# A change to a kernel

A Trainium2 kernel in Tile for eight cores. Each change is traced through the code before it is run; then its result is given, and at the end why.

## The inputs

From the reference program:

~~~python
D_MODEL = 1024
BATCH = 1
SEQ = 256
DEPTH = 2
CTX_LEN = 256
GRID_W = 64
EPS = 1e-6
NEG = -1e30
LB_FLOOR = 1e-30
ML_HEADS = 4
ML_HD = 96
ML_W = ML_HEADS * ML_HD
ML_CHUNK = 64
M_INIT = -1e30
HG_HEADS = 4
HG_DV = 64
HG_DK = 128
HG_W = HG_HEADS * HG_DV
HG_FW = HG_HEADS * HG_DK
HG_CHUNK = 32
DA_HEADS = 4
DA_HD = 48
DA_VD = 2 * DA_HD
DA_W = DA_HEADS * DA_VD
Q_BLOCK = 128
ROPE_BASE = 10000.0
D_MIX = ML_W + HG_W + DA_W
D_FF = ((8 * D_MODEL + 3 * 256 - 1) // (3 * 256)) * 256
IN_SIZES = (ML_W, ML_W, ML_W, ML_W, 2 * ML_HEADS, 2 * ML_HEADS,
            HG_FW, 2 * HG_FW, HG_W, HG_W,
            2 * DA_HEADS * DA_HD, 2 * DA_HEADS * DA_HD, DA_W)
D_IN = sum(IN_SIZES)
kernel_name = 'hybrid_mlstm_hgrn2_diffattn_dit_block'
_drawn_inputs = setup_float32
def setup_float32(seed: int = 0) -> dict:
    key = jax.random.key(0)
    ks = jax.random.split(key, 24)
    f32 = jnp.float32
    L = DEPTH
    D = D_MODEL
    def nrm(k, shape, s):
        return s * jax.random.normal(k, shape, f32)
    return {
        'x': nrm(ks[0], (BATCH, SEQ, D), 1.0),
        'c': nrm(ks[1], (BATCH, D), 1.0),
        'ctx': nrm(ks[2], (BATCH, CTX_LEN, D), 1.0),
        'c_ctx': nrm(ks[3], (D,), 1.0),
        'w_ada': nrm(ks[4], (L, D, 6 * D), 0.5 * D ** -0.5),
        'b_ada': nrm(ks[5], (L, 6 * D), 0.02),
        'g_pre_mix': 1.0 + nrm(ks[6], (L, D), 0.1),
        'g_post_mix': 1.0 + nrm(ks[7], (L, D), 0.1),
        'g_pre_ffn': 1.0 + nrm(ks[8], (L, D), 0.1),
        'g_post_ffn': 1.0 + nrm(ks[9], (L, D), 0.1),
        'w_in': nrm(ks[10], (L, D, D_IN), D ** -0.5),
        'b_in': nrm(ks[11], (L, D_IN), 0.02),
        'w_out': nrm(ks[12], (L, D_MIX, D), D_MIX ** -0.5),
        'ml_f_bias': jnp.linspace(3.0, 6.0, 2 * ML_HEADS, dtype=f32)[None] + nrm(ks[13], (L, 2 * ML_HEADS), 0.1),
        'ml_norm': 1.0 + nrm(ks[14], (L, ML_W), 0.1),
        'hg_lb': nrm(ks[15], (L, 2 * HG_FW), 1.0),
        'hg_norm': 1.0 + nrm(ks[16], (L, HG_W), 0.1),
        'da_lambda': nrm(ks[17], (L, 4, DA_HD), 0.1),
        'da_norm': 1.0 + nrm(ks[18], (L, DA_VD), 0.1),
        'w_ffn_gate': nrm(ks[19], (L, D, D_FF), D ** -0.5),
        'w_ffn_up': nrm(ks[20], (L, D, D_FF), D ** -0.5),
        'w_ffn_down': nrm(ks[21], (L, D_FF, D), D_FF ** -0.5),
    }
def setup_float32(seed=0):
    import zlib
    import numpy as np
    out = dict(_drawn_inputs(seed))
    spreads = {}
    factors = {}
    for name, (base, spread) in spreads.items():
        noise = np.random.default_rng([zlib.crc32(name.encode()), seed]).standard_normal(out[name].shape)
        drawn = base * np.exp(spread * noise) if base else spread * noise
        out[name] = jnp.asarray(drawn.astype(out[name].dtype))
    for name, factor in factors.items():
        out[name] = (out[name] * factor).astype(out[name].dtype)
    return out
def setup_inputs():
    return {k: jnp.asarray(v).astype(jnp.bfloat16) for k, v in setup_float32(0).items()}
~~~

## The kernel

This version passes the check below. Parts that the changes do not touch are left out, as marked.

~~~python
import math
import numpy as np
import ml_dtypes
import concourse.bass as bass
import concourse.tile as tile
from concourse import mybir
from concourse.kernels.custom_comms.mesh import (
    tile_mesh_allgather_device,
    tile_mesh_alltoall_device,
)
BF = mybir.dt.bfloat16
F32 = mybir.dt.float32
I8 = mybir.dt.int8
A = mybir.AluOpType
AF = mybir.ActivationFunctionType
AX = mybir.AxisListType
GROUPS = [list(range(8))]
EPS = 1e-6
NEG = -1e30
EXP_SET = "natural_log_exp_and_others"
SILU_SET = "silu_and_others"
CLAMP = -43.0
# ... lines 23 to 31 left out
T_MV, T_G, T_HI, T_DV = 0, 96, 100, 164
# ... lines 33 to 41 left out
def _consts():
# ... lines 43 to 79 left out
    return dict(
        ident=np.eye(128).astype(bf), tri=tri.astype(bf), lev=lev.astype(bf), masks=masks.astype(bf),
        rope=rope_g, perm=perm.astype(bf), half=half_mask,
    )
def kernel(tc, ins, outs):
    nc = tc.nc
    V, S, G, PE, SP = nc.vector, nc.scalar, nc.gpsimd, nc.tensor, nc.sync
# ... lines 87 to 91 left out
    v_g = v_pid // 4
# ... lines 93 to 95 left out
    ds = bass.ds
# ... lines 97 to 103 left out
    ):
        cnt = [0]
        def T(shape, dt=F32, name=None):
            cnt[0] += 1
            nm = (name or "t") + str(cnt[0])
            return pers.tile(shape, dt, name=nm, tag=nm)
        def W(shape, dt, tag, bufs=None):
            cnt[0] += 1
            kw = {} if bufs is None else {"bufs": bufs}
            return work.tile(shape, dt, name=tag + str(cnt[0]), tag=tag, **kw)
        def PB(pool, shape, dt=F32):
            cnt[0] += 1
            return pool.tile(shape, dt, name="ps" + str(cnt[0]), tag=pool.name)
# ... lines 117 to 127 left out
        S.dma_start(out=crow[0:8, :], in_=ins["c"][0].rearrange("(k p) -> k p", p=128))
        S.dma_start(out=crow[8:16, :], in_=ins["c_ctx"].rearrange("(k p) -> k p", p=128))
        ident = T([128, 128], BF, "ident")
        S.dma_start(out=ident[:], in_=nc.inline_tensor(K["ident"], name="c_ident")[:])
        rows = T([128, 128], BF, "rows")
        R_ADA = 64
        S.dma_start(out=rows[R_ADA:R_ADA + 12, :], in_=ins["b_ada"].rearrange("l (j p) -> (l j) p", p=128))
# ... lines 135 to 142 left out
        def warm(lhsT, n, rhs=None):
            ps = PS([128, 512])
            r = ident[:].unsqueeze(1).to_broadcast([128, 4, 128]) if rhs is None else rhs
            for _ in range(n):
                PE.matmul(ps[:, 0:r.free_size()], lhsT=lhsT, rhs=r, start=True, stop=True)
# ... lines 148 to 180 left out
        wout, wg, wu, wd = [], [], [], []
        def load_wout(l, after=None):
            w = ins["w_out"][l]
            wout.append(pers.tile([128, 4, 2, 1024], BF, name="wout%d" % l, tag="wout"))
# ... lines 185 to 193 left out
        def load_ffn(l, after=None):
            ffn = pers.tile([128, 2 * 8 * 352 + 3 * 1024], BF, name="ffn%d" % l, tag="ffn")
# ... lines 196 to 208 left out
        V.tensor_scalar(out=cv[:], in0=p_c[:], scalar1=CLAMP * 2, scalar2=None, op0=A.max)
        ce = T([128, 16], F32, "ce")
        S.activation(out=ce[:], in_=cv[:], func=AF.Exp, scale=-1.0)
        V.tensor_scalar(out=ce[:], in0=ce[:], scalar1=1.0, scalar2=None, op0=A.add)
        V.reciprocal(out=ce[:], in_=ce[:])
        sc = T([128, 2, 8], BF, "sc")
        V.tensor_tensor(out=sc[:].rearrange("p a k -> p (a k)"), in0=p_c[:], in1=ce[:], op=A.mult)
# ... lines 216 to 218 left out
        V.tensor_copy(out=cols[:], in_=p_rows[:])
        eps_t = T([128, 1], F32, "eps")
# ... lines 221 to 223 left out
        def ada(l, then=None):
# ... lines 225 to 239 left out
            a1, gg1, a2, gg2 = (T([128, 8, 2], F32, "am") for _ in range(4))
# ... lines 241 to 282 left out
        hT0 = T([128, 8, 4, 128], BF, "hT0")
        for k in range(8):
# ... lines 285 to 287 left out
            for sec in range(2):
                src = pt[:, 2 * sec:2 * sec + 2, :].rearrange("p a t -> p (a t)")
                dst = hT0[:, k, 2 * sec:2 * sec + 2, :].rearrange("p a t -> p (a t)")
                if (k + sec) % 2 == 0:
                    V.tensor_scalar(out=dst, in0=src, scalar1=mod0["a1"][:, k, sec:sec + 1],
                                    scalar2=mod0["s1"][:, k, sec:sec + 1], op0=A.mult, op1=A.add)
                else:
                    S.activation(out=dst, in_=src, func=AF.Identity,
                                 scale=mod0["a1"][:, k, sec:sec + 1], bias=mod0["s1"][:, k, sec:sec + 1])
        ones_bf = T([128, 128], BF, "ones")
# ... lines 298 to 303 left out
        V.tensor_scalar(out=neg_i[:], in0=ident[:], scalar1=-1.0, scalar2=None, op0=A.mult)
# ... lines 305 to 307 left out
        for l in range(2):
            for c, o, x, n in ((BM, 0, 4, 96), (BH, O_HQ, 3, 128), (BV, O_HI, 2, 64), (BD, O_DQ, 3, 96)):
                src = brow_all[:, l, o:o + 4 * x * n].rearrange("a (x h n) -> a x h n", x=x, h=4)
# ... lines 311 to 328 left out
        for l in range(2):
            for i, (o, n) in enumerate(((BM + 96, 96), (BD + 96, 96), (BM, 96), (BH, 128), (BD, 96))):
                PE.matmul(p_b[0:n, l, i:i + 1], lhsT=brow[:, l, o:o + n], rhs=ones_bf[0:1, 0:1], start=True, stop=True)
        bcols = T([128, 2, 5], F32, "bcols")
        V.tensor_copy(out=bcols[:], in_=p_b[:])
# ... lines 334 to 340 left out
        def small_rows():
            for l in range(2):
                G.dma_start(out=lbrow[0:1, l], in_=ins["hg_lb"][l].rearrange("(d h p) -> h d p", d=2, h=4)[ds(g_h, 1)])
            G.dma_start(out=grow[0:1, :, 0:96], in_=ins["ml_norm"][:, ds(g_h * 96, 96)].unsqueeze(0))
            G.dma_start(out=grow[0:1, :, 96:160], in_=ins["hg_norm"][:, ds(g_h * 64, 64)].unsqueeze(0))
            G.dma_start(out=grow[0:1, :, 160:256], in_=ins["da_norm"][:, :].unsqueeze(0))
            G.dma_start(out=lrow[:], in_=ins["da_lambda"][:, :, :].unsqueeze(0))
            p_gn = PT([128, 512], F32)
            PE.matmul(p_gn[:], lhsT=ones_bf[0:1, :], rhs=grow[:].rearrange("a l c -> a (l c)"), start=True, stop=True)
# ... lines 350 to 356 left out
            S.activation(out=lsum[:], in_=lsum[:], func=AF.Exp)
            lam_r = T([1, 2], F32, "lamr")
            V.tensor_tensor(out=lam_r[:], in0=lsum[:, 0:4:2], in1=lsum[:, 1:4:2], op=A.subtract)
            for l in range(2):
                V.tensor_scalar(out=lam_r[:, l:l + 1], in0=lam_r[:, l:l + 1], scalar1=lam_init[l], scalar2=None, op0=A.add)
            p_l = PT([128, 2], F32)
            PE.matmul(p_l[:], lhsT=ones_f[0:1, :], rhs=lam_r[:], start=True, stop=True)
# ... lines 364 to 368 left out
        def lower_bounds():
            p = PT([128, 256], F32)
            PE.matmul(p[:], lhsT=ones_bf[0:1, :], rhs=lbrow[:, 1].rearrange("a d c -> a (d c)"), start=True, stop=False)
            PE.matmul(p[:], lhsT=neg_row[:], rhs=lbrow[:, 0].rearrange("a d c -> a (d c)"), start=False, stop=True)
# ... lines 373 to 377 left out
            S.activation(out=e[:], in_=e[:], func=AF.Exp, scale=-1.0)
            S.activation(out=e[:], in_=e[:], func=AF.Ln, bias=1.0)
            V.scalar_tensor_tensor(out=o[:, 0], in0=d[:], scalar=0.0, in1=e[:], op0=A.min, op1=A.subtract)
            S.activation(out=o[:, 0], in_=o[:, 0], func=AF.Exp)
            V.tensor_scalar(out=o[:, 0], in0=o[:, 0], scalar1=1e-30, scalar2=None, op0=A.max)
            V.scalar_tensor_tensor(out=o[:, 1], in0=d[:], scalar=0.0, in1=e[:], op0=A.max, op1=A.add)
            V.tensor_scalar(out=o[:, 1], in0=o[:, 1], scalar1=-1.0, scalar2=LN_S, op0=A.mult, op1=A.add)
            v = o[:].rearrange("p x (d c) -> p x d c", d=2)
            return v[:, 0], v[:, 1]
        ysends = [T([128, 8, 2, 32], BF, "ysend"), T([128, 8, 2, 32], BF, "ysend")]
        for t in ysends:
            G.memset(t[:], 0.0)
        lbs = {}
# ... lines 391 to 397 stand in the diff
            bcol = lambda i, n=96: bcols[0:n, l, i:i + 1]
            flat = lambda ap: ap.rearrange("p a t -> p (a t)")
            def proj(pool, c, n, mov, nt):
                ps = PB(pool, [128, 512])
                for k in range(8):
                    PE.matmul(ps[0:n, 0:nt], lhsT=w[:, k, c:c + n], rhs=mov(k), start=(k == 0), stop=(k == 7))
                return ps
            mov_all = lambda k: flat(hT[:, k])
            mov_own = lambda k: flat(hT[:, k, 1:1 + ns, :])
            tm = W([128, 4, 260], BF, "tm", 1)
            gsel = W([128, 4, 4], F32, "gsel", 1)
            u, E_ = W([128, 4, 2, 128], F32, "q0", 1)[:], W([128, 4, 2, 128], F32, "q1", 1)[:]
# ... lines 410 to 418 left out
            mmf = lambda o, lh, r, st, sp: PE.matmul(o, lhsT=lh, rhs=r, start=st, stop=sp)
            def rope_raw(ps, bias, n):
                raw = W([96, 512], BF, "draw")
                S.activation(out=raw[:, 0:n], in_=ps[0:96, 0:n], func=AF.Identity, bias=bias)
                return raw
            def roped(raw, n, m, r0, dst):
                pr = PB(p_hg, [128, 256])
                PE.matmul(pr[0:96, 0:m], lhsT=perm[:], rhs=raw[:, 0:m], start=True, stop=True)
# ... lines 427 to 430 left out
                V.tensor_tensor(out=dst[:, 0:m], in0=ta[:, 0:m], in1=tb[:, 0:m], op=A.add)
                if m < n:
                    G.tensor_copy(out=dst[:, m:n], in_=raw[:, m:n])
            def p_t(a):
                ps = PB(p_att, [128, 260])
                for k in range(8):
                    PE.matmul(ps[:], lhsT=hT[:, k, a, :], rhs=w[:, k, C_T:C_T + 260], start=(k == 0), stop=False)
                PE.matmul(ps[:, T_G + 2:T_G + 4], lhsT=ones_bf[0:1, :], rhs=frow[:, l, :], start=False, stop=False)
                PE.matmul(ps[:], lhsT=ones_bf[0:1, :], rhs=trow[:, l, :], start=False, stop=True)
                V.tensor_copy(out=gsel[:, a, :], in_=ps[:, T_G:T_G + 4])
                S.activation(out=tm[:, a, :], in_=ps[:], func=AF.Copy)
            lfh = W([128, 2, 2, 4], BF, "lfh", 1)
            def log_forget():
# ... lines 444 to 447 left out
                S.activation(out=t1[:], in_=t1[:], func=AF.Exp, scale=-1.0)
                S.activation(out=t1[:], in_=t1[:], func=AF.Ln, bias=1.0)
# ... lines 450 to 452 left out
            def p_f(b):
                ps = PB(p_hg, [128, 2, 256])
                for q in range(2):
                    a = 2 * b + q
                    for k in range(8):
                        PE.matmul(ps[:, q, :], lhsT=hT[:, k, a, :], rhs=w[:, k, C_F:C_F + 256], start=(k == 0), stop=False)
                    PE.matmul(ps[:, q, :], lhsT=ones_bf[0:1, :], rhs=brow[:, l, BH + 128:BH + 384], start=False, stop=True)
                V.tensor_scalar(out=u[:, 2 * b:2 * b + 2].rearrange("p a d c -> p (a d c)"), in0=ps[:].rearrange("p a c -> p (a c)"),
                                scalar1=-80.0, scalar2=None, op0=A.max)
            bown = W([128, 2, 2], F32, "bown", 1)
            dgs = []
            def cum_forget():
                pb = PB(p_sm, [128, 2, 4])
                for x in range(2):
                    la = lfh[:, x, 0, :]
                    mmf(pb[:, 0, :], tri[:, 2, :], la, x == 0, False)
                    mmf(pb[:, 0, 2:3], ones_bf[:], la[:, 3:4], False, False)
                    mmf(pb[:, 0, 0:2], ones_bf[:], la[:, 3:4].to_broadcast([128, 2]), False, False)
                    mmf(pb[:, 0, 0:2], ones_bf[:], la[:, 2:3].to_broadcast([128, 2]), False, False)
                    mmf(pb[:, 0, 1:2], ones_bf[:], la[:, 0:1], False, x == 1)
                for x in range(2):
                    lb_ = lfh[:, x, 1, :]
                    mmf(pb[:, 1, :], tri[:, 3, :], lb_, x == 0, False)
                    mmf(pb[:, 1, 3:4], ones_bf[:], lb_[:, 2:3], False, False)
                    mmf(pb[:, 1, 1:2], ones_bf[:], lb_[:, 2:3], False, False)
                    mmf(pb[:, 1, 1:2], ones_bf[:], lb_[:, 3:4], False, x == 1)
                gg = W([128, 2, 4], F32, "gg", 1)
                V.tensor_tensor(out=gg[:], in0=gsel[:, :, 0:2].rearrange("p a d -> p d a"), in1=pb[:], op=A.subtract)
                V.tensor_copy(out=bown[:, :, 0:ns], in_=pb[:, :, 1:1 + ns])
                for d in range(2):
                    dg = W([128, 4, 128], F32, "pm")
                    V.tensor_tensor(out=dg[:], in0=ident_f[:].unsqueeze(1).to_broadcast([128, 4, 128]),
                                    in1=gg[:, d, :].unsqueeze(2).to_broadcast([128, 4, 128]), op=A.mult)
                    dgs.append(dg)
            def p_g2():
                for d in range(2):
                    pg = PB(p_g, [128, 512])
                    PE.matmul(pg[:], lhsT=ones_f[:], rhs=flat(dgs[d][:]), start=True, stop=True)
                    Gm.append(pg)
            half = lambda q: (lambda k: flat(hT[:, k, 2 * q:2 * q + 2, :]))
            raws = {}
            def p_mk(q):
                ps = proj(p_att, C_MK, 96, half(q), 256)
                S.activation(out=mk[:, 256 * q:256 * q + 256], in_=ps[0:96, 0:256], func=AF.Identity, bias=bcol(0))
            def p_mq():
                ps = proj(p_att, C_MQ, 96, mov_own, on)
                V.tensor_scalar(out=flat(mq[:, 0:ns]), in0=ps[0:96, 0:on], scalar1=bcol(2), scalar2=96.0 ** -0.5, op0=A.add, op1=A.mult)
            def p_dk(q):
                ps = proj(p_att, C_DK, 96, half(q), 256)
                if q == 0:
                    raws["k"] = rope_raw(ps, bcol(1), 256)
                else:
                    S.activation(out=dk[:, 256:512], in_=ps[0:96, 0:256], func=AF.Identity, bias=bcol(1))
            def p_hq():
                ps = proj(p_att, C_HQ, 128, mov_own, on)
                S.activation(out=hq, in_=ps[:, 0:on], func=AF.Identity, bias=bcol(3, 128))
            def p_dq():
                ps = proj(p_att, C_DQ, 96, mov_own, on)
                raws["q"] = rope_raw(ps, bcol(4), on)
            def rope_k():
                roped(raws["k"], 256, 256, 0, dk)
            def rope_q():
                roped(raws["q"], on, 128, 128, dq)
            def p_og():
                pog = PB(p_att, [128, 2, 160])
                for i in range(ns):
                    for k in range(8):
                        PE.matmul(pog[:, i, :], lhsT=hT[:, k, 1 + i, :], rhs=w[:, k, C_OG:C_OG + 160], start=(k == 0), stop=False)
                    PE.matmul(pog[:, i, :], lhsT=ones_bf[0:1, :], rhs=orow[:, l, :], start=False, stop=True)
                V.tensor_scalar(out=og[:, 0:ns], in0=pog[:, 0:ns], scalar1=CLAMP, scalar2=None, op0=A.max)
                S.activation(out=gt[:, 0:ns, 96:160], in_=pog[:, 0:ns, 96:160], func=AF.Copy)
            hq = W([128, 256], F32, "hq", 1)[:, 0:on]
            if l == 0:
                with tc.manual_schedule(engines={mybir.EngineType.PE}):
                    p_t(0), p_t(1), p_t(2), p_t(3), log_forget()
                    p_f(0), p_f(1), cum_forget()
# ... lines 529 to 543 stand in the diff
            for j in range(2):
                V.tensor_scalar(out=dqj[:, j, 0:on], in0=dq[:, 0:on], scalar1=hmask[:, j:j + 1], scalar2=None, op0=A.mult)
            hqe = W([128, 256], F32, "ta")[:, 0:on]
            V.tensor_scalar(out=hqe, in0=hq, scalar1=CLAMP, scalar2=None, op0=A.max)
            S.activation(out=hqe, in_=hqe, func=AF.Exp, scale=-1.0)
            S.activation(out=hqe, in_=hqe, func=AF.Ln, bias=1.0)
            S.activation(out=hqe, in_=hqe, func=AF.Exp, scale=-1.0)
            V.tensor_tensor(out=flat(qs[:, 0:ns]), in0=hq, in1=hqe, op=A.mult)
            if after_projections is not None:
                after_projections()
# ... lines 554 to 556 left out
            def out_part(i, x, po):
                lo, hi = PARTS[x]
                jk = W([128, 96], BF, "jk")
                S.activation(out=jk[:, 0:hi - lo], in_=po, func=AF.Square, scale=(hi - lo) ** -0.5, accum_out=ss[:, i, x:x + 1])
                V.tensor_copy(out=ocat[:, i, lo:hi], in_=po)
            def weighted_av(i, x, terms, v0, dv):
                pt = PB(p_att, [128, 4, 128])
                lo = min(t[1] for t in terms)
                for j in range(lo, 4):
                    use = [t for t in terms if t[1] <= j <= t[2]]
                    for n_, (av, _, _, dgm) in enumerate(use):
# ... lines 568 to 573 stand in the diff
                out_part(i, x, po[:])
            Mx = W([128, 2, 2], F32, "Mx", 1)
            nMx = W([128, 2, 2], F32, "nMx", 1)
            emt = W([128, 2, 2], F32, "emt", 1)
            den = W([128, 2, 2], F32, "den", 1)
            tmpx = W([128, 2], F32, "tmpx", 1)
            dmc = {}
            if ns == 2:
                for d in range(2):
                    dmc[d] = W([128, 128], F32, "dmc", 2)
                    V.tensor_tensor_reduce(out=dmc[d][:], in0=Gm[d][:, 256:384], in1=mm[:, d, :], scale=1.0, scalar=-3e38,
                                           op0=A.add, op1=A.max, accum_out=Mx[:, d, 1:2])
                V.reduce_max(out=tmpx[:, 0:1], in_=Gm[0][:, 384:512], axis=AX.X)
                V.tensor_tensor(out=Mx[:, 0, 1:2], in0=Mx[:, 0, 1:2], in1=tmpx[:, 0:1], op=A.max)
            for d in range(2):
                V.tensor_tensor(out=Gm[d][:, 128:256], in0=Gm[d][:, 128:256], in1=mm[:, d, :], op=A.add)
# ... lines 590 to 592 left out
            S.activation(out=emt[:, :, 0:ns], in_=emt[:, :, 0:ns], func=AF.Exp)
            La, Lp = W([128, 4, 2, 128], F32, "q2", 1)[:], W([128, 4, 2, 128], F32, "q3", 1)[:]
            LKS = W([128, 2, 2, 4, 2, 128], BF, "zs", 1)
            LK = LKS[:, 0]
            all_ = lambda t: t.rearrange("p a d c -> p (a d c)")
            S.activation(out=all_(E_), in_=all_(u), func=AF.Exp, scale=-1.0)
            S.activation(out=all_(Lp), in_=all_(E_), func=AF.Ln, scale=2.0 ** -57, bias=lns_t[:])
            if l == 0:
                V.tensor_scalar(out=all_(La), in0=all_(E_), scalar1=1e-30, scalar2=None, op0=A.mult)
                V.scalar_tensor_tensor(out=LK[:, 1].rearrange("p a d c -> p (a d c)"), in0=all_(u), scalar=-LN_S, in1=all_(Lp), op0=A.add, op1=A.add)
            else:
                lb, ln1m = lbs["lb"], lbs["ln1m"]
                V.tensor_tensor(out=La, in0=E_, in1=lb.unsqueeze(1).to_broadcast([128, 4, 2, 128]), op=A.mult)
                G.tensor_tensor(out=u, in0=u, in1=ln1m.unsqueeze(1).to_broadcast([128, 4, 2, 128]), op=A.subtract)
                V.tensor_tensor(out=LK[:, 1].rearrange("p a d c -> p (a d c)"), in0=all_(u), in1=all_(Lp), op=A.add)
            S.activation(out=all_(La), in_=all_(La), func=AF.Ln, scale=2.0 ** -57, bias=lns_t[:])
# ... lines 609 to 611 left out
            V.tensor_copy(out=LS[:, 0].rearrange("p x a c -> p (x a) c"), in_=lkv[:, :, ds(1 - v_g, 1), :].rearrange("p y d c -> p y (d c)"))
            V.tensor_copy(out=LS[:, 1].rearrange("p x a c -> p (x a) c"), in_=lkv[:, :, ds(v_g, 1), :].rearrange("p y d c -> p y (d c)"))
            KA, KB = PB(p_hg, [128, 4, 128]), PB(p_hg, [128, 2, 128])
# ... lines 615 to 619 left out
            mmf(KA[:, 1:3, :], ones_bf[:], LA[:, 0:1, :].to_broadcast([128, 2, 128]), False, False)
            mmf(KA[:, 2, :], ones_bf[:], LA[:, 2, :], False, True)
# ... lines 622 to 628 left out
            mmf(KB[:, 0, :], ones_bf[:], LB[:, 3, :], False, True)
            kst = W([128, 6, 128], BF, "kst", 1)
            S.activation(out=kst[:, 0:na], in_=KA[:, 0:na], func=AF.Exp)
            S.activation(out=kst[:, 4:6], in_=KB[:], func=AF.Exp)
            vv = lambda a: tm[:, a, T_HI:T_HI + 64]
            pst = PB(p_hg, [128, 3, 64])
            for n_, (j, a) in enumerate(((0, 0), (1, 2), (2, 3))):
                mmf(pst[:, 0, :], kst[:, j, :], vv(a), n_ == 0, n_ == 2)
            for n_, (j, a) in enumerate(((4, 2), (5, 3))):
# ... lines 638 to 642 left out
            pR = PB(p_hg, [128, 3, 128])
# ... lines 644 to 647 left out
            if ns == 1:
                S.activation(out=xR[:, 0], in_=pR[:, 0], func=AF.Exp)
                S.activation(out=xR[:, 2], in_=pR[:, 2], func=AF.Exp)
            else:
                S.activation(out=xR[:], in_=pR[:], func=AF.Exp)
            V.tensor_tensor(out=xR[:, 2], in0=xR[:, 2], in1=qs[:, 0], op=A.mult)
            def mlstm_out(i):
                pS = PB(p_att, [128, 512])
                k0 = 256 * i
                PE.matmul(pS[:, k0:512], lhsT=mq[:, i, :], rhs=mk[:, k0:512], start=True, stop=True)
                terms = []
                for d in range(2):
                    dd = W([128, 512], BF, "dd", 3)
                    if i == 0:
                        lo, hi = 128 * d, 512
                        S.activation(out=dd[:, lo:hi], in_=Gm[d][:, lo:hi], func=AF.Exp, bias=nMx[:, d, i:i + 1])
                    else:
                        lo, hi = 256, 512 - 128 * d
                        S.activation(out=dd[:, 256:384], in_=dmc[d][:], func=AF.Exp, bias=nMx[:, d, i:i + 1])
                        if d == 0:
                            S.activation(out=dd[:, 384:512], in_=Gm[d][:, 384:512], func=AF.Exp, bias=nMx[:, d, i:i + 1])
                    av = W([128, 512], BF, "av", 4)
                    V.tensor_tensor_reduce(out=av[:, lo:hi], in0=pS[:, lo:hi], in1=dd[:, lo:hi], scale=1.0, scalar=0.0,
                                           op0=A.mult, op1=A.add, accum_out=den[:, d, i:i + 1])
                    dgm = W([128, 128], BF, "dgm", 4)
                    terms.append((av, lo // 128, hi // 128 - 1, dgm))
                V.tensor_tensor(out=emt[:, :, i], in0=den[:, :, i], in1=emt[:, :, i], op=A.max)
                V.scalar_tensor_tensor(out=den[:, :, i], in0=den[:, :, i], scalar=-1.0, in1=emt[:, :, i], op0=A.mult, op1=A.max)
# ... lines 676 to 682 stand in the diff
                zs = W([128, 2], F32, "dzs")
                rz = W([128, 2], F32, "drz")
                terms = []
                for j in range(2):
                    pS = PB(p_att, [128, 512])
                    PE.matmul(pS[:, k0:512], lhsT=dqj[:, j, i * 128:i * 128 + 128], rhs=dk[:, k0:512], start=True, stop=True)
                    V.reduce_max(out=mx[:, j:j + 1], in_=pS[:, k0:512], axis=AX.X, negate=True)
                    e = W([128, 512], BF, "de", 4)
# ... lines 691 to 700 stand in the diff
                for qk in (1, 0):
                    for d in range(2):
                        e = d if qk == 1 else 1 - d
                        for li, b in enumerate(LEVELS):
                            o = X[(0 if qk == 1 else 2) + li // 4][:, li % 4, :].rearrange("p (n e b) -> p n e b", e=2, b=b)[:, :, e, :]
                            has_l = not (qk == 1 and b == 1)
# ... lines 707 to 714 left out
                for t in range(4):
                    S.activation(out=Xe[:, 4 * t:4 * t + 4], in_=X[t][:], func=AF.Exp)
                V.tensor_tensor(out=Xe[:, 8:16], in0=Xe[:, 8:16], in1=qs[:, i].unsqueeze(1).to_broadcast([128, 8, 128]), op=A.mult)
                pm = W([128, 8, 128], BF, "pm")
                for hf in range(2):
                    P = PB(p_hg, [128, 4, 128])
# ... lines 721 to 739 left out
            def finish(i):
                rstd_cols(rs[:, i], ss[:, i], 1.0)
                for x, (lo, hi) in enumerate(PARTS):
                    gsrc = og[:, i, lo:hi] if x < 2 else gain[:, l, lo:hi]
                    V.scalar_tensor_tensor(out=yb[:, i, lo:hi], in0=ocat[:, i, lo:hi], scalar=rs[:, i, x:x + 1], in1=gsrc, op0=A.mult, op1=A.mult)
                pt = PB(p_att, [128, 2, 128], BF)
                for f in range(2):
                    PE.transpose(pt[:, f, :], yb[:, i, f * 128:f * 128 + 128], ident[:])
                ysend = ysends[(l + i) % 2]
                V.tensor_copy(out=ysend[:, ds(v_g * 4, 4), :, :].rearrange("p r f t -> p f r t"),
                              in_=pt[:].rearrange("p f (r t) -> p f r t", t=32))
                yrecv = W([128, 8, 2, 32], BF, "yrecv")
                if l == 1:
                    warm(ident[:], 3, ysend[:].rearrange("p r f t -> p (r f t)"))
                tile_mesh_alltoall_device(tc, yrecv[:].rearrange("p r f t -> p r (f t)"), ysend[:].rearrange("p r f t -> p r (f t)"),
                                          replica_groups=GROUPS)
                ymix = W([128, 4, 2, 32], BF, "ymix")
                G.tensor_copy(out=ymix[:].rearrange("p r f t -> p r (f t)"), in_=yrecv[:, ds(g_g * 4, 4)].rearrange("p r f t -> p r (f t)"))
                return ymix
            o_ = og[:, 0:ns]
            S.activation(out=o_, in_=o_, func=AF.Exp, scale=-1.0)
            S.activation(out=o_, in_=o_, func=AF.Ln, bias=1.0)
            S.activation(out=o_, in_=o_, func=AF.Exp, scale=-1.0)
            V.tensor_tensor(out=o_, in0=o_, in1=gain[:, l, 0:160].unsqueeze(1).to_broadcast([128, ns, 160]), op=A.mult)
# ... lines 764 to 916 stand in the diff
            for k in range(8):
                PE.transpose(p_x[:, k, :], xown[:, k * 128:(k + 1) * 128], ident[0:64, 0:64])
            V.tensor_copy(out=xres[:].rearrange("p k s i -> p (k s i)"), in_=p_x[:].rearrange("p k t -> p (k t)"))
            small_rows()
            mods[1] = ada(1)
            win[1] = pers.tile([128, 8, N_WIN], BF, name="win1", tag="wa")
            load_win_a(1)
            load_win_b(1)
        def next_weights():
# ... lines 926 to 943 stand in the diff
        V.tensor_copy(out=xb[:], in_=xres[:, :, 0, :])
        po = PT([128, 2, 128])
        for q in range(4):
            for j in range(2):
                PE.transpose(po[32 * q:32 * q + 32, j, :], xb[:, 2 * q + j, :], ident[:])
        xo = W([128, 256], BF, "tb")
        V.tensor_copy(out=xo[:], in_=po[:].rearrange("p j c -> p (j c)"))
        xall = W([128, 8, 256], BF, "q0", 1)
        tile_mesh_allgather_device(tc, xall[:], xo[:], "R p f -> S p R f", replica_groups=GROUPS)
# ... lines 953 to 955 left out
~~~

## The check

Each version is built for the chip and then run in the instruction-level simulator with its race detector on. The run must end, and the outputs must be finite and agree with the reference within bounds. A version can fail by a data race, a semaphore race, a deadlock, NaN or inf, wrong values, a read of memory that it has not written, or a refusal by the build. The simulator fills memory that was never written with NaN and refuses most reads of bytes that still belong to an earlier tile. Tile gives a tile its slot at its first write; tiles of one tag take their slots in the order in which the code first writes them, while other ready work may be reordered; a deadlock over slots is found when the kernel is built. The race detector takes semaphore waits and drains, with what follows from them, as order. Queue order serves between TensorE's matmuls and transposes, except in the row-tile case below; on another engine it does not order a compute instruction's write after an earlier compute instruction's read, whatever the distance. It also counts as data races, when nothing orders them, two engines on one PSUM bank and 32-partition quadrant, reads included; two matmuls from different row tiles of one tiling mode into one bank and quadrant; and two Pool instructions in which different Q7 cores both read or both write the same 16 partitions, the cores being counted from each operand's start partition. A wait on an engine's compute instruction covers its earlier compute instructions. Most reads of SBUF or PSUM bytes last written under another tensor's name are refused, padding included.

## Change 1, to the kernel above

~~~diff
--- before.py
+++ after.py
@@ -391,7 +391,153 @@
         def rstd_cols(dst, src, n):
             S.activation(out=dst, in_=src, func=AF.Ln, scale=1.0 / n, bias=eps_t[:])
             S.activation(out=dst, in_=dst, func=AF.Exp, scale=-0.5)
-        def mixers(l, hT, after_projections=None, on_lat=None):
+        xres = T([128, 8, 2, 32], F32, "xres")
+        ENG = {mybir.EngineType.PE, mybir.EngineType.DVE, mybir.EngineType.Activation}
+        def bsum(sq):
+            pss = PB(p_sm, [128, 32])
+            for k in range(8):
+                PE.matmul(pss[:], lhsT=ones_bf[:], rhs=sq[:, k, :], start=(k == 0), stop=(k == 7))
+            return pss
+        def bsum_rstd(pss):
+            r = W([128, 32], F32, "rstdw", 3)
+            S.activation(out=r[:], in_=pss[:], func=AF.Ln, scale=1.0 / 1024, bias=eps_t[:])
+            S.activation(out=r[:], in_=r[:], func=AF.Exp, scale=-0.5)
+            return r[:].unsqueeze(1).to_broadcast([128, 8, 32])
+        def sec(m, i):
+            return m[:, :, i].unsqueeze(2).to_broadcast([128, 8, 32])
+        def chain(z, gg, a, s, i, dst, n_warm=0):
+            pz = PB(p_g, [128, 8, 32])
+            z(pz)
+            yield
+            sq = W([128, 8, 32], BF, "sq", 2)
+            S.activation(out=sq[:], in_=pz[:], func=AF.Square)
+            zg = W([128, 8, 32], F32, "zg2", 2)
+            V.tensor_tensor(out=zg[:], in0=pz[:], in1=sec(gg, i), op=A.mult)
+            pss = bsum(sq)
+            yield
+            r = bsum_rstd(pss)
+            V.tensor_tensor(out=zg[:], in0=zg[:], in1=r, op=A.mult)
+            V.tensor_tensor(out=xres[:, :, i, :], in0=xres[:, :, i, :], in1=zg[:], op=A.add)
+            if a is None:
+                return
+            yield
+            sq = W([128, 8, 32], BF, "sq", 2)
+            S.activation(out=sq[:], in_=xres[:, :, i, :], func=AF.Square)
+            xg = W([128, 8, 32], F32, "zg2", 2)
+            V.tensor_tensor(out=xg[:], in0=xres[:, :, i, :], in1=sec(a, i), op=A.mult)
+            pss = bsum(sq)
+            yield
+            r = bsum_rstd(pss)
+            V.tensor_tensor(out=xg[:], in0=xg[:], in1=r, op=A.mult)
+            h = W([128, 8, 32], BF, "h2")
+            V.tensor_tensor(out=h[:], in0=xg[:], in1=sec(s, i), op=A.add)
+            if n_warm:
+                warm(ident[:], n_warm, flat3(h[:]))
+            tile_mesh_allgather_device(tc, flat4(dst[:]), flat3(h[:]), "R p f -> S p R f", replica_groups=GROUPS)
+            yield
+        def run(*gens):
+            for g in gens:
+                for _ in g:
+                    pass
+        flat3 = lambda ap: ap.rearrange("p k t -> p (k t)")
+        flat4 = lambda ap: ap.rearrange("p r k t -> p r (k t)")
+        halls = {}
+        def out_proj(l, i, ymix):
+            m = mods[l]
+            def z(pz):
+                for j in range(8):
+                    for x in range(8):
+                        PE.matmul(pz[:, j, :], lhsT=wout[l][:, x // 2, x % 2, j * 128:j * 128 + 128], rhs=ymix[:, x // 2, x % 2, :],
+                                  start=(x == 0), stop=(x == 7))
+            halls[i] = W([128, 8, 8, 32], BF, ("q0", "q3")[i], 1)
+            return chain(z, m["gg1"], m["a2"], m["s2"], i, halls[i], 14 if l == 1 else 10 * (1 - i))
+        def ffn(l, i):
+            m = mods[l]
+            hall = halls[i]
+            act = W([128, 3, 256], BF, "act", 2)
+            if l == 1:
+                tc.keep_in_program_order(S.preload_act_table_set(SILU_SET))
+            pgus = {}
+            def gate_up(f):
+                fw = 128 if f < 2 else 96
+                pgus[f] = PB(p_att, [128, 2, 256])
+                for x, wt in enumerate((wg[l], wu[l])):
+                    for k in range(8):
+                        PE.matmul(pgus[f][0:fw, x, :], lhsT=wt[:, k, f * 128:f * 128 + fw], rhs=hall[:, :, k, :], start=(k == 0), stop=(k == 7))
+            sgs = {}
+            def silu_pre(f):
+                fw = 128 if f < 2 else 96
+                sg = sgs[f] = W([128, 256], F32, "sg2", 2)[0:fw, :]
+                gp = pgus[f][0:fw, 0, :]
+                if l == 1:
+                    S.activation(out=sg, in_=gp, func=AF.Silu)
+                else:
+                    V.tensor_scalar(out=sg, in0=gp, scalar1=CLAMP, scalar2=None, op0=A.max)
+                    S.activation(out=sg, in_=sg, func=AF.Exp, scale=-1.0)
+                    S.activation(out=sg, in_=sg, func=AF.Ln, bias=1.0)
+                    S.activation(out=sg, in_=sg, func=AF.Exp, scale=-1.0)
+            def silu_post(f):
+                fw = 128 if f < 2 else 96
+                if l == 0:
+                    V.tensor_tensor(out=sgs[f], in0=sgs[f], in1=pgus[f][0:fw, 0, :], op=A.mult)
+                V.tensor_tensor(out=act[0:fw, f, :], in0=sgs[f], in1=pgus[f][0:fw, 1, :], op=A.mult)
+            gate_up(0)
+            yield
+            silu_pre(0)
+            gate_up(1)
+            yield
+            silu_pre(1)
+            silu_post(0)
+            gate_up(2)
+            yield
+            silu_pre(2)
+            silu_post(1)
+            yield
+            silu_post(2)
+            zs = W([128, 8, 8, 32], BF, ("q1", "q4")[i], 1)
+            pds = [PB(p, [128, 2, 256]) for p in (p_hg, p_hg, p_g, p_att)]
+            def down(jj, q, fs):
+                j = 2 * jj + q
+                for f in fs:
+                    fw = 128 if f < 2 else 96
+                    PE.matmul(pds[jj][:, q, :], lhsT=wd[l][0:fw, f, j * 128:j * 128 + 128], rhs=act[0:fw, f, :], start=(f == 0), stop=(f == 2))
+            for jj in range(4):
+                down(jj, 0, (0, 1))
+            yield
+            for jj in range(4):
+                down(jj, 0, (2,))
+                down(jj, 1, (0, 1, 2))
+                src = pds[jj][:].rearrange("p j (r t) -> p r j t", t=32)
+                if jj % 2 == 0:
+                    V.tensor_copy(out=zs[:, :, 2 * jj:2 * jj + 2, :], in_=src)
+                else:
+                    S.activation(out=zs[:, :, 2 * jj:2 * jj + 2, :], in_=src, func=AF.Copy)
+                if jj == 1:
+                    yield
+            zr = W([128, 8, 8, 32], BF, ("q2", "q5")[i], 1)
+            if l == 1:
+                tc.keep_in_program_order(S.preload_act_table_set(EXP_SET))
+                warm(ident[:], 14, zs[:, :, 7, :])
+            tile_mesh_alltoall_device(tc, flat4(zr[:]), flat4(zs[:]), replica_groups=GROUPS)
+            zrs[i] = zr
+            yield
+        zrs = {}
+        def ffn_out(l, i):
+            def z(pz):
+                for r in range(8):
+                    PE.matmul(flat3(pz[:]), lhsT=ident[:], rhs=flat3(zrs[i][:, r]), start=(r == 0), stop=(r == 7))
+            if l == 1:
+                return chain(z, mods[l]["gg2"], None, None, i, None)
+            halls[i] = W([128, 8, 8, 32], BF, ("q0", "q3")[i], 1)
+            return chain(z, mods[l]["gg2"], mods[1]["a1"], mods[1]["s1"], i, halls[i])
+        def next_input(i):
+            src = halls[i][:].rearrange("p r k c -> p k r c")
+            dst = hT0[:].rearrange("p k a (r c) -> p k a r c", c=32)
+            for tile, g in ((1 + i, v_g), (3 * i, 1 - v_g)) if i == 1 else ((3 * i, 1 - v_g), (1 + i, v_g)):
+                for kh in range(2):
+                    kk = slice(4 * kh, 4 * kh + 4)
+                    V.tensor_copy(out=dst[:, kk, tile], in_=src[:, kk, ds(g * 4, 4), :])
+        def mixers(l, hT, after_projections=None):
             ns = 2 if l == 0 else 1
             w = win[l]
             on = 128 * ns
@@ -529,15 +675,17 @@
                     p_mk(0), p_mk(1), p_g2(), p_mq(), p_dk(0), p_dk(1), p_hq(), rope_k(), p_dq(), p_og(), rope_q()
             else:
                 with tc.manual_schedule(engines=ENG):
-                    p_t(0), p_t(1), p_f(0)
-                    next(ctx_in), next(ctx_in)
+                    p_t(0), p_t(1)
+                    next(ctx_in)
                     p_dk(0)
                     next(ctx_in)
-                    p_dq()
+                    p_dq(), p_mk(0)
                     next(ctx_in)
-                    p_mk(0)
+                    p_mq(), rope_k()
                     next(ctx_in)
-                    rope_k(), p_mq(), rope_q(), p_hq(), p_og()
+                    p_f(0)
+                    next(ctx_in)
+                    rope_q(), p_hq(), p_og()
                     next_input(1)
                 with tc.manual_schedule(engines={mybir.EngineType.PE}):
                     p_t(2), p_t(3), log_forget(), p_f(1), cum_forget(), p_mk(1), p_dk(1), p_g2()
@@ -568,6 +716,7 @@
                         PE.matmul(pt[:, j, :], lhsT=av[:, j * 128:j * 128 + 128], rhs=dgm[:], start=(n_ == 0), stop=(n_ == len(use) - 1))
                 aT = W([128, 4, 128], BF, "aT", 3)
                 S.activation(out=aT[:, lo:4], in_=pt[:, lo:4], func=AF.Copy)
+                yield
                 po = PT([128, dv], F32)
                 for j in range(lo, 4):
                     PE.matmul(po[:], lhsT=aT[:, j, :], rhs=tm[:, j, v0:v0 + dv], start=(j == lo), stop=(j == 3))
@@ -676,7 +825,7 @@
                 V.reciprocal(out=den[:, :, i], in_=den[:, :, i])
                 for d in range(2):
                     V.tensor_scalar(out=terms[d][3][:], in0=ident[:], scalar1=den[:, d, i:i + 1], scalar2=None, op0=A.mult)
-                weighted_av(i, 0, terms, T_MV, 96)
+                run(weighted_av(i, 0, terms, T_MV, 96))
             def diff_out(i):
                 k0 = 256 * i
                 mx = W([128, 2], F32, "dmx")
@@ -691,10 +840,11 @@
                     S.activation(out=e[:, k0:512], in_=pS[:, k0:512], func=AF.Exp, bias=mx[:, j:j + 1], accum_out=zs[:, j:j + 1])
                     dgm = W([128, 128], BF, "dgm", 4)
                     terms.append((e, k0 // 128, 3, dgm))
+                yield
                 V.reciprocal(out=rz[:], in_=zs[:])
                 V.tensor_scalar(out=terms[0][3][:], in0=ident[:], scalar1=rz[:, 0:1], scalar2=None, op0=A.mult)
                 V.tensor_scalar(out=terms[1][3][:], in0=ident[:], scalar1=rz[:, 1:2], scalar2=neglam[:, l:l + 1], op0=A.mult, op1=A.mult)
-                weighted_av(i, 2, terms, T_DV, 96)
+                yield from weighted_av(i, 2, terms, T_DV, 96)
             def hgrn_out(i):
                 a = 1 + i
                 X = [PB(p_hg, [128, 4, 128]) for _ in range(4)]
@@ -764,153 +914,21 @@
             V.tensor_tensor(out=og[:, 0:ns, 96:160], in0=og[:, 0:ns, 96:160], in1=gt[:, 0:ns, 96:160], op=A.mult)
             mlstm_out(0)
             hgrn_out(0)
-            diff_out(0)
+            run(diff_out(0))
             y_lat = finish(0)
             if ns == 1:
-                return on_lat(y_lat)
+                return run(out_proj(1, 0, y_lat))
             mlstm_out(1)
             hgrn_out(1)
-            diff_out(1)
-            on_lat(y_lat)
-            return finish(1)
-        xres = T([128, 8, 2, 32], F32, "xres")
+            lat = out_proj(0, 0, y_lat)
+            with tc.manual_schedule(engines=ENG):
+                diff = diff_out(1)
+                next(diff), next(lat), next(diff), next(lat), next(lat)
+                run(diff)
+                y_ctx = finish(1)
+                run(lat)
+                return y_ctx
         ENG = {mybir.EngineType.PE, mybir.EngineType.DVE, mybir.EngineType.Activation}
-        def bsum(sq):
-            pss = PB(p_sm, [128, 32])
-            for k in range(8):
-                PE.matmul(pss[:], lhsT=ones_bf[:], rhs=sq[:, k, :], start=(k == 0), stop=(k == 7))
-            return pss
-        def bsum_rstd(pss):
-            r = W([128, 32], F32, "rstdw", 3)
-            S.activation(out=r[:], in_=pss[:], func=AF.Ln, scale=1.0 / 1024, bias=eps_t[:])
-            S.activation(out=r[:], in_=r[:], func=AF.Exp, scale=-0.5)
-            return r[:].unsqueeze(1).to_broadcast([128, 8, 32])
-        def sec(m, i):
-            return m[:, :, i].unsqueeze(2).to_broadcast([128, 8, 32])
-        def chain(z, gg, a, s, i, dst, n_warm=0):
-            pz = PB(p_g, [128, 8, 32])
-            z(pz)
-            yield
-            sq = W([128, 8, 32], BF, "sq", 2)
-            S.activation(out=sq[:], in_=pz[:], func=AF.Square)
-            zg = W([128, 8, 32], F32, "zg2", 2)
-            V.tensor_tensor(out=zg[:], in0=pz[:], in1=sec(gg, i), op=A.mult)
-            pss = bsum(sq)
-            yield
-            r = bsum_rstd(pss)
-            V.tensor_tensor(out=zg[:], in0=zg[:], in1=r, op=A.mult)
-            V.tensor_tensor(out=xres[:, :, i, :], in0=xres[:, :, i, :], in1=zg[:], op=A.add)
-            if a is None:
-                return
-            yield
-            sq = W([128, 8, 32], BF, "sq", 2)
-            S.activation(out=sq[:], in_=xres[:, :, i, :], func=AF.Square)
-            xg = W([128, 8, 32], F32, "zg2", 2)
-            V.tensor_tensor(out=xg[:], in0=xres[:, :, i, :], in1=sec(a, i), op=A.mult)
-            pss = bsum(sq)
-            yield
-            r = bsum_rstd(pss)
-            V.tensor_tensor(out=xg[:], in0=xg[:], in1=r, op=A.mult)
-            h = W([128, 8, 32], BF, "h2")
-            V.tensor_tensor(out=h[:], in0=xg[:], in1=sec(s, i), op=A.add)
-            if n_warm:
-                warm(ident[:], n_warm, flat3(h[:]))
-            tile_mesh_allgather_device(tc, flat4(dst[:]), flat3(h[:]), "R p f -> S p R f", replica_groups=GROUPS)
-            yield
-        def run(*gens):
-            for g in gens:
-                for _ in g:
-                    pass
-        flat3 = lambda ap: ap.rearrange("p k t -> p (k t)")
-        flat4 = lambda ap: ap.rearrange("p r k t -> p r (k t)")
-        halls = {}
-        def out_proj(l, i, ymix):
-            m = mods[l]
-            def z(pz):
-                for j in range(8):
-                    for x in range(8):
-                        PE.matmul(pz[:, j, :], lhsT=wout[l][:, x // 2, x % 2, j * 128:j * 128 + 128], rhs=ymix[:, x // 2, x % 2, :],
-                                  start=(x == 0), stop=(x == 7))
-            halls[i] = W([128, 8, 8, 32], BF, ("q0", "q3")[i], 1)
-            return chain(z, m["gg1"], m["a2"], m["s2"], i, halls[i], 14 if l == 1 else 0)
-        def ffn(l, i):
-            m = mods[l]
-            hall = halls[i]
-            act = W([128, 3, 256], BF, "act", 2)
-            if l == 1:
-                tc.keep_in_program_order(S.preload_act_table_set(SILU_SET))
-            pgus = {}
-            def gate_up(f):
-                fw = 128 if f < 2 else 96
-                pgus[f] = PB(p_att, [128, 2, 256])
-                for x, wt in enumerate((wg[l], wu[l])):
-                    for k in range(8):
-                        PE.matmul(pgus[f][0:fw, x, :], lhsT=wt[:, k, f * 128:f * 128 + fw], rhs=hall[:, :, k, :], start=(k == 0), stop=(k == 7))
-            def silu(f):
-                fw = 128 if f < 2 else 96
-                gp, up = pgus[f][0:fw, 0, :], pgus[f][0:fw, 1, :]
-                sg = W([128, 256], F32, "sg2", 2)[0:fw, :]
-                if l == 1:
-                    S.activation(out=sg, in_=gp, func=AF.Silu)
-                else:
-                    V.tensor_scalar(out=sg, in0=gp, scalar1=CLAMP, scalar2=None, op0=A.max)
-                    S.activation(out=sg, in_=sg, func=AF.Exp, scale=-1.0)
-                    S.activation(out=sg, in_=sg, func=AF.Ln, bias=1.0)
-                    S.activation(out=sg, in_=sg, func=AF.Exp, scale=-1.0)
-                    V.tensor_tensor(out=sg, in0=sg, in1=gp, op=A.mult)
-                V.tensor_tensor(out=act[0:fw, f, :], in0=sg, in1=up, op=A.mult)
-            gate_up(0)
-            gate_up(1)
-            silu(0)
-            yield
-            gate_up(2)
-            silu(1)
-            yield
-            silu(2)
-            yield
-            zs = W([128, 8, 8, 32], BF, ("q1", "q4")[i], 1)
-            pds = [PB(p, [128, 2, 256]) for p in (p_hg, p_hg, p_g, p_att)]
-            def down(jj, q, fs):
-                j = 2 * jj + q
-                for f in fs:
-                    fw = 128 if f < 2 else 96
-                    PE.matmul(pds[jj][:, q, :], lhsT=wd[l][0:fw, f, j * 128:j * 128 + 128], rhs=act[0:fw, f, :], start=(f == 0), stop=(f == 2))
-            for jj in range(4):
-                down(jj, 0, (0, 1))
-            yield
-            for jj in range(4):
-                down(jj, 0, (2,))
-                down(jj, 1, (0, 1, 2))
-                src = pds[jj][:].rearrange("p j (r t) -> p r j t", t=32)
-                if jj % 2 == 0:
-                    V.tensor_copy(out=zs[:, :, 2 * jj:2 * jj + 2, :], in_=src)
-                else:
-                    S.activation(out=zs[:, :, 2 * jj:2 * jj + 2, :], in_=src, func=AF.Copy)
-                if jj == 1:
-                    yield
-            zr = W([128, 8, 8, 32], BF, ("q2", "q5")[i], 1)
-            if l == 1:
-                tc.keep_in_program_order(S.preload_act_table_set(EXP_SET))
-                warm(ident[:], 14, zs[:, :, 7, :])
-            tile_mesh_alltoall_device(tc, flat4(zr[:]), flat4(zs[:]), replica_groups=GROUPS)
-            zrs[i] = zr
-            yield
-        zrs = {}
-        def ffn_out(l, i):
-            def z(pz):
-                for r in range(8):
-                    PE.matmul(flat3(pz[:]), lhsT=ident[:], rhs=flat3(zrs[i][:, r]), start=(r == 0), stop=(r == 7))
-            if l == 1:
-                return chain(z, mods[l]["gg2"], None, None, i, None)
-            halls[i] = W([128, 8, 8, 32], BF, ("q0", "q3")[i], 1)
-            return chain(z, mods[l]["gg2"], mods[1]["a1"], mods[1]["s1"], i, halls[i])
-        def next_input(i):
-            src = halls[i][:].rearrange("p r k c -> p k r c")
-            dst = hT0[:].rearrange("p k a (r c) -> p k a r c", c=32)
-            for kh in range(2):
-                kk = slice(4 * kh, 4 * kh + 4)
-                V.tensor_copy(out=dst[:, kk, 1 + i], in_=src[:, kk, ds(v_g * 4, 4), :])
-                V.tensor_copy(out=dst[:, kk, 3 * i], in_=src[:, kk, ds((1 - v_g) * 4, 4), :])
         mods = [mod0, None]
         def prepare_next():
             p_x = PT([128, 8, 64])
@@ -926,18 +944,21 @@
             lbs["lb"], lbs["ln1m"] = lower_bounds()
             load_wout(1, hT0[0:1, 0, 2, 0:1])
             load_ffn(1, hT0[0:1, 0, 2, 0:1])
-        y_ctx = mixers(0, hT0, prepare_next, lambda y: run(out_proj(0, 0, y)))
-        def interleave(main, other, after):
-            for n, _ in enumerate(main):
-                for _ in range(after.get(n, 0)):
-                    next(other)
-            run(other)
+        y_ctx = mixers(0, hT0, prepare_next)
         with tc.manual_schedule(engines=ENG):
-            interleave(ffn(0, 0), out_proj(0, 1, y_ctx), {0: 1, 1: 1, 2: 1, 3: 1, 4: 1})
-            interleave(ffn(0, 1), ffn_out(0, 0), {0: 1, 1: 1, 2: 1, 3: 1, 4: 1})
+            ctx, lat = out_proj(0, 1, y_ctx), ffn(0, 0)
+            next(ctx)
+            for _ in range(4):
+                next(lat), next(ctx)
+            run(lat)
+            lat, ctx = ffn_out(0, 0), ffn(0, 1)
+            next(ctx), next(ctx)
+            for _ in range(4):
+                next(lat), next(ctx)
+            run(lat, ctx)
             next_input(0)
         ctx_in = ffn_out(0, 1)
-        mixers(1, hT0, next_weights, lambda y: run(out_proj(1, 0, y)))
+        mixers(1, hT0, next_weights)
         run(ffn(1, 0))
         run(ffn_out(1, 0))
         xb = W([128, 8, 32], BF, "ta")
~~~

### Trace

1. Hunks in diff order.
 - `xres`, `ENG`, `bsum`, `chain`, `run`, `out_proj`, `ffn`, `ffn_out` and `next_input` move above `mixers`. `out_proj` takes `10 * (1 - i)` warm matmuls at l=0. `silu` splits into `silu_pre`/`silu_post` (tag "sg2", 2 slots; pool `p_att`). `next_input` reorders its copies into `hT0`. `mixers` loses `on_lat`.
 - The l=1 projections move `p_f(0)`, `p_mk(0)`, `p_mq` among the `next(ctx_in)` calls (`p_hg`, `p_att`, `p_g`, `p_sm`).
 - `weighted_av` yields after `aT`; `mlstm_out` wraps it in `run`; `diff_out` yields after its loop and delegates.
 - The tail of `mixers` interleaves `diff_out(1)` with `out_proj(0, 0, y_lat)` under `manual_schedule(ENG)`; `finish(1)` comes before the end of `lat`.
 - The old definitions go, except a second `ENG`. The driver replaces `interleave` with explicit `next` calls.

2. Are all names bound when used? `mixers` itself contains no `yield`; those are in nested functions, so it still executes when called. `mods`, `zrs`, `halls` and `wout` are closures bound before `y_ctx = mixers(0, hT0, prepare_next)`. The early `for sec in range(2)` precedes `def sec`, so the function wins. In `next_input` the loop name `tile` is local, and the module is not used there. `mods[1]` is set by `prepare_next`, which runs inside `mixers(0)`, before `ffn_out(0, 0)` reads it. Names hold.

3. Does a bare `next` run past a generator's end? `chain` with `a` set yields five times: after z, after the first `pss`, after the `xres` update, after the second `pss`, after the allgather.
 `diff_out` yields twice: before `V.reciprocal(out=rz[:]...` and inside `weighted_av`.
 Tail of `mixers(0)`: diff 1, lat 1, diff 2, lat 2, lat 3, then `run(diff)`, `finish(1)`, `run(lat)`. Two and three bare calls, within limits.
 Driver, first half: `next(ctx)` plus four gives five of five. `lat` gets four of ffn's seven yields, then `run`.
 Second half: `ctx` takes 2+4=6 of seven, `lat` four of five, then `run(lat, ctx)`.
 `mixers(1)`: `next(ctx_in)` occurs after `p_t(1)`, `p_dk(0)`, `p_mk(0)`, `rope_k()`, `p_f(0)`: five, the last issuing the allgather before `next_input(1)`. No StopIteration and no stage missing.

4. Is any generator body bound to the wrong `halls` or `zrs`? `ffn` is a generator, so `hall = halls[i]` is read at its first `next`. For `ffn(0, 0)` that is the `out_proj(0, 0)` tile. `ffn_out(0, 0)` is a plain function and rebinds `halls[0]` at the call, but `ffn(0, 0)` has already finished through `run(lat)`. `ffn(0, 1)` reads `halls[1]`, still that of `out_proj(0, 1)`, because `ffn_out(0, 1)` is called only after the block. `zrs[0]` is assigned at the end of `run(lat)`, before `z` reads it. `next_input(0)` reads the new `halls[0]` after `run(lat, ctx)`. Correct data.

5. `silu`, by hand, for f=0,1,2. Order: gate 0 | pre 0, gate 1 | pre 1, post 0, gate 2 | pre 2, post 1 | post 2. "sg2" has two slots: sgs[2] is first written in pre 2, after post 0 read sgs[0]; at most two live. For `p_att`, with two slots gate 2 would need pgus[0] released; post 0 is its last reader, earlier in program order, and waits only for pre 0. Two slots suffice, and `pds[3]` is written after post 2. The product is unchanged: at l=0 post multiplies by gate `[0:fw, 0, :]`, then by up; at l=1 Silu has already included the gate. For f=2 fw is 96, and `down` reads `act[0:96, 2]`. `act` is fully written before `down(jj, 0, (2,))`, and entries 0 and 1 before `(0, 1)`. Closed.

6. PSUM slots in the tail of `mixers(0)`, where PE, DVE and ACT follow program order. PE: two `pS` (`p_att`), `pz` (`p_g`), `pt` (`p_att`), `pss` (`p_sm`), `po`, the finish transposes, `pss`, the warms. Is any tile wanted before its predecessor's last reader? `pS` is read by `reduce_max` and Exp before the first yield. `pt` is read by the `aT` copy just before the second yield. `pz` is read by Square and by the `zg` product in lat 2. The first `pss` is read in lat 3, before `po`, so even one shared slot would move on. The second `pss` is written and read inside `run(lat)`. `pz` follows both `Gm` tiles, last read in `mlstm_out(1)` at the latest, written before the block. No cycle appears; bufs of these pools are in left-out lines, but the order needs no two unread tiles of one chain.

7. Two engines on one PSUM bank: `pz` is read by ACT and DVE in lat 2. The Trainium skill's PSUM page treats two readers of a bank and quadrant as a collision. Both reads are on one tile, and Tile serializes same-bank pairs of two engines within a tensor; two live tiles do not share a bank. That closes it. For the silu split, `gp` and `up` are one tile too: the DVE read in post and ACT's in pre at l=1 are ordered likewise.

8. SBUF slots. "q0": `u` is last used by `hgrn_out(1)`, before the allgather that first writes `halls[0]`. In `mixers(1)` `u` takes q0 after `next_input(0)` read `halls[0]`; `p_f(0)` writes it on DVE later in order. "q3": the new `halls[1]` is first written at the fifth `next(ctx_in)`, after ffn(0,1)'s gate matmuls; `Lp` comes after `next_input(1)`. "q5" zr is read in stage 1 of `ctx_in`. "zg2" and "sq", two slots each: no two chains are open together, and each chain uses two. "dgm", four slots: diff's two are first written after mlstm's are done with or in free slots. "ymix": y_ctx's copy is after lat's z in the code, so even one slot would not cycle: z does not wait for `finish(1)`.

9. Collective order. Previously allgather of h (latent), then alltoall of y_ctx; now the reverse, as `run(lat)` follows `finish(1)`. Does the latent allgather depend on y_ctx or vice versa? `h` comes from `xres` and `pz`, with nothing of `y_ctx`; `ysend` from `yb`. `ysends[(l + i) % 2]` keeps separate buffers for i=0 and i=1. All eight cores run one program, so the order agrees. The helper's semaphores are not printed; the verdict assumes Tile's tracking of them. In the driver the ctx allgather precedes latent zs, and ffn_out(0,0)'s precedes zs 1.

10. Projections at l=1. `p_dk(0)`, `p_mk(0)` read tiles 0 and 1 by `half(0)`; `p_dq`, `p_mq`, `p_hq`, `p_og` read tile 1 (ns=1); `p_f(0)` reads a=0,1. All are written by `next_input(0)`. `rope_k` follows `p_dk(0)` and `rope_q` follows `p_dq`; both "draw" tiles are alive together, as in the previous order. `roped` and `p_f(0)` take `p_hg` in turn, each read at once by DVE. Closed.

11. `next_input` values: i=0 gives tile 0 with `1 - v_g` and tile 1 with `v_g`; i=1 gives tile 2 with `v_g` and tile 3 with `1 - v_g`. The former code wrote the same, `1 + i` with v_g and `3 * i` with the other; only order differs.

12. New warms: `warm(ident[:], 10, flat3(h[:]))`: moving operand [128,256] bf16, output 256 fp32 in one bank, start and stop each time; h is fully written by DVE, and the result is unused. Legal.

13. Correcting step 6 for width: `finish(1)` inside the block puts its ACT and DVE work ahead of lat's fourth stage; that stage waits for nothing in `y_ctx`, and `finish(1)` needs `ss` from `run(diff)`, earlier. No reversal.

14. Weighing: no certain fault is found. The riskiest new access is `pz`/`pss` of `lat` in the middle of `diff_out(1)` under fixed engine order; it is closed by readers always preceding the next request, as in `next(diff), next(lat), next(diff), next(lat), next(lat)`. The residue is the swapped collective order and unseen pool sizes. A pass is forecast.

Verdict before the run: it passes the check (chance of passing: 80 in 100).

### Result

The version passed the check.

## Why change 1 passed

A near version deadlocked:

~~~text
concourse.bass_interp.DeadlockException: Deadlock detected!
Tile ps221_1255 (needed by I-1256, InstMatmult from kernel.py::722) is waiting for a slot of tag 'p_sm' of pool 'p_sm' (bufs=1); all of that tag's slots are held by ps220_1246.
If the tiles on a line above must be live at the same time, raise bufs= for their tag or give some of them another tag.
Core 0, ins I-1257, InstMatmult from kernel.py::722 deadlocked waiting for instruction I-1256, InstMatmult from kernel.py::722 to start in instruction I-1257
Core 0, ins I-1259, InstActivation from kernel.py::708 deadlocked waiting for instruction I-1257, InstMatmult from kernel.py::722 to complete in instruction I-1259
[cut]
~~~

From that version to this one:

~~~diff
--- before.py
+++ after.py
@@ -924,7 +924,6 @@
             with tc.manual_schedule(engines=ENG):
                 diff = diff_out(1)
-                next(diff), next(lat), next(diff), next(lat)
+                next(diff), next(lat), next(diff), next(lat), next(lat)
                 run(diff)
-                next(lat)
                 y_ctx = finish(1)
                 run(lat)
~~~

The place most likely to break is `p_sm`, which the message gives as `bufs=1`. `bsum` takes its `pss` there, and the near version's message shows `po` of `weighted_av` asking for the same slot (`PT` is defined in left-out lines).

Inside `manual_schedule(engines=ENG)`, PE, DVE and ACT keep the written order. In the near version the second `next(lat)` wrote `pss`, then `run(diff)` issued the `po` matmuls and `out_part`'s Square, and only afterwards `next(lat)` issued `bsum_rstd`. The Ln that frees `pss` thus stood behind the Square on ACT. The Square waits for the `po` matmuls, and these wait for the slot.

By count from the hunk headers, I-1256 and I-1257 at `kernel.py::722` are the `po` matmul and I-1259 at `::708` is the Square. The holder `ps220_1246` is `pss`: tile names carry the counter `cnt`, and in the near version `pss` is the last tile requested before `po`, which is `ps221`.

The passing line, `next(diff), next(lat), next(diff), next(lat), next(lat)`, puts the Ln before the Square in ACT order, so the slot comes free without waiting for `po`. The second `pss` comes in `run(lat)`, after `out_part` has read `po`. The rule, that a one-slot tag needs the holder's last reader ahead of the next tile's dependents on each fixed engine, comes from the code and the message.

On a chip. No chip run of this version is shown, and a pass in the simulator leaves that open.

The trace in hindsight. The forecast was right. Step 6 decided it: "The first `pss` is read in lat 3, before `po`, so even one shared slot would move on."

- Step 5, "waits only for pre 0", is false. At l=0 `silu_pre(1)` stands before `silu_post(0)`, so on DVE its clamp, which needs `gate_up(1)`, comes first; there is still no cycle.
- Step 8, "each chain uses two", is false for `ffn_out(1, 0)`, which returns at `a is None` after one. Its "`u` is last used by `hgrn_out(1)`" has no support in the printed lines, where the last use of `u` is in making `LK`, before `mlstm_out(0)`; the q0 conclusion stands.
- Step 9, "`ffn_out(0,0)`'s precedes zs 1", is false for the copies. Six `next(ctx)` calls pass jj 0 and 1 before that allgather; it precedes only the copies of jj 2 and 3 and the alltoall.

Steps 6 and 9 left pool sizes and the collective helpers unseen; the pass settles both for the simulator. Step 10's DVE reads in `roped` stand partly in left-out lines.

To carry over. When generator stages are interleaved under a fixed engine order, check for each one-slot PSUM tag that the holder's last reader is issued before the other generator's next tile of that tag and that tile's readers.
